# A change to a kernel

A Trainium2 kernel in Tile. Each change is traced through the code before it is run; then its result is given, and at the end why.

## The inputs

From the reference program:

~~~python
D_MODEL = 1024
BATCH = 1
SEQ = 512
DEPTH = 2
CHUNK = 64
HEAD_DIM = 64
N_HEADS_A = 8
N_IDX_HEADS = 8
D_IDX = 64
TOPK_MAX = 256
Q_BLOCK = 128
N_HEADS_B = 8
N_PAST_CHUNKS = 8
BAND = (N_PAST_CHUNKS + 1) * CHUNK
REL_LO = -(CHUNK - 1)
REL_HI = 256
N_REL = REL_HI - REL_LO + 1
ROT_DIM = HEAD_DIM // 4
ROPE_THETA = 500000.0
D_FF = -(-8 * D_MODEL // (3 * 256)) * 256
EPS = 1e-6
W_A = N_HEADS_A * HEAD_DIM
W_B = N_HEADS_B * HEAD_DIM
INDEX_SCALE = (D_IDX ** -0.5) * (N_IDX_HEADS ** -0.5)
IN_SIZES = (W_A, HEAD_DIM, HEAD_DIM, N_IDX_HEADS * D_IDX, D_IDX, N_IDX_HEADS,
            W_B, W_B, W_B, D_MODEL, D_MODEL)
D_IN = sum(IN_SIZES)
kernel_name = 'chunk_causal_hybrid_dsa_band_attention_block'
_drawn_inputs = setup_inputs
def setup_inputs(seed: int = 0) -> dict:
    key = jax.random.key(seed)
    ks = jax.random.split(key, 20)
    f32 = jnp.float32
    D = D_MODEL
    nrm = lambda k, shape, scale: jax.random.normal(k, shape, f32) * scale
    x = nrm(ks[0], (BATCH, SEQ, D), 1.0)
    c = nrm(ks[1], (BATCH, D), 1.0)
    offset = jax.random.randint(ks[2], (BATCH, 1), 0, 4096, dtype=jnp.int32)
    positions = (offset + jnp.arange(SEQ, dtype=jnp.int32)[None, :]).astype(jnp.int32)
    return {
        'x': x,
        'c': c,
        'positions': positions,
        'w_ada': nrm(ks[3], (DEPTH, D, 6 * D), 0.5 * D ** -0.5),
        'b_ada': nrm(ks[4], (DEPTH, 6 * D), 0.02),
        'g_mix': 1.0 + nrm(ks[5], (DEPTH, D), 0.02),
        'w_in': nrm(ks[6], (DEPTH, D, D_IN), D ** -0.5),
        'b_in': nrm(ks[7], (DEPTH, D_IN), 0.02),
        'qn_a': 1.0 + nrm(ks[8], (DEPTH, HEAD_DIM), 0.02),
        'kn_a': 1.0 + nrm(ks[9], (DEPTH, HEAD_DIM), 0.02),
        'qn_b': 1.0 + nrm(ks[10], (DEPTH, HEAD_DIM), 0.02),
        'kn_b': 1.0 + nrm(ks[11], (DEPTH, HEAD_DIM), 0.02),
        'rel_bias': nrm(ks[12], (DEPTH, N_HEADS_B, N_REL), 0.1),
        'w_oa': nrm(ks[13], (DEPTH, W_A, D), W_A ** -0.5),
        'w_ob': nrm(ks[14], (DEPTH, W_B, D), W_B ** -0.5),
        'w_out': nrm(ks[15], (DEPTH, D, D), D ** -0.5),
        'g_ffn': 1.0 + nrm(ks[16], (DEPTH, D), 0.02),
        'w_gu': nrm(ks[17], (DEPTH, D, 2 * D_FF), D ** -0.5),
        'w_down': nrm(ks[18], (DEPTH, D_FF, D), D_FF ** -0.5),
    }
def setup_inputs(seed=0):
    import zlib
    import numpy as np
    out = dict(_drawn_inputs(seed))
    spreads = {}
    factors = {'g_mix': 8.0,
     'b_in': 6.628,
     'qn_a': 8.0,
     'kn_a': 8.0,
     'qn_b': 8.0,
     'kn_b': 8.0,
     'rel_bias': 8.0,
     'g_ffn': 6.64}
    for name, (base, spread) in spreads.items():
        noise = np.random.default_rng([zlib.crc32(name.encode()), seed]).standard_normal(out[name].shape)
        drawn = base * np.exp(spread * noise) if base else spread * noise
        out[name] = jnp.asarray(drawn.astype(out[name].dtype))
    for name, factor in factors.items():
        out[name] = (out[name] * factor).astype(out[name].dtype)
    return out
~~~

## The kernel

This version passes the check below. Parts that the changes do not touch are left out, as marked.

~~~python
import bisect
import heapq
from contextlib import ExitStack
import numpy as np
import concourse.bass as bass
import concourse.tile as tile
from concourse import mybir
from concourse._compat import with_exitstack
F32 = mybir.dt.float32
F32R = mybir.dt.float32r
I32 = mybir.dt.int32
AF = mybir.ActivationFunctionType
OP = mybir.AluOpType
# ... lines 14 to 17 left out
KC = D // 128
TB = L // 128
# ... lines 20 to 36 left out
PE_ADA = (8, 9, 10)
CONC = (0, 1)
PAIRED = (1,)
EARLY_GATE = True
# ... lines 41 to 51 stand in the diff
        pass
def weave(main, side, ratio, lead=0.0):
    done, spent, due = False, 0.0, lead
    for cost in main:
        spent += cost
        while not done and spent >= due:
            step = next(side, None)
            if step is None:
# ... lines 60 to 92 left out
    shape = []
# ... lines 94 to 106 left out
    def bitcast(self, dt):
        return View(self.tile, self.v, self.how + (("bitcast", (dt,), {}),))
# ... lines 109 to 133 left out
class StandIn(View):
    def __init__(self, pool, shape, dt, name, tag, bufs, psum):
        shape = tuple(shape)
        if shape not in GEOM:
            GEOM[shape] = np.empty(shape, np.int8)
        self.base = GEOM[shape]
        self.F = self.base.size // shape[0]
        super().__init__(self, self.base, ())
        self.pool, self.args, self.kw = pool, (list(shape), dt), dict(name=name)
# ... lines 143 to 148 stand in the diff
        if self.made is None:
            self.made = self.pool.tile(*self.args, **self.kw)
        return self.made
class Node:
    __slots__ = ("i", "eng", "calls", "busy", "lat", "pred", "after", "succ", "port", "kind", "nbytes", "rank", "start", "left",
                 "ready", "done", "hold", "gap")
class Program:
    def __init__(self, nc):
        self.nodes, self.slots, self.open, self.last = [], {}, None, None
        self.kept, self.idle, self.far, self.hold, self.gap = {}, False, False, 0.0, 0.0
        self.eng = {"PE": nc.tensor, "DVE": nc.vector, "ACT": nc.scalar, "POOL": nc.gpsimd, "SP": nc.sync}
    def pool(self, pool, psum=False):
        return StandInPool(self, pool, psum)
# ... lines 162 to 170 left out
        n.pred, n.after, n.succ, n.port, n.kind, n.nbytes = set(), set(), [], False, "", 0
        n.hold, n.gap = self.hold, self.gap
# ... lines 173 to 180 left out
    def add(self, eng, method, args, kw):
# ... lines 182 to 187 left out
        n.calls.append((method, args, kw))
        writes = [args[0]] if isinstance(args[0], View) else []
        reads = [a for a in args[1:] if isinstance(a, View)]
        for k, a in kw.items():
            if isinstance(a, View):
                (writes if k == "accum_out" else reads).append(a)
        busy, lat, port = cost(eng, method, writes, reads, args, kw)
        n.lat = n.busy + lat
        n.busy += busy
        n.port |= port
        if method == "dma_start":
            w = (writes + reads)[0]
# ... lines 200 to 206 stand in the diff
        if eng == "PE" and kw.get("tile_position") is not None:
            n.kind = "tiled"
        for a in reads:
            self.touch(n, a, False)
        for a in writes:
            self.touch(n, a, True)
    def touch(self, n, a, write):
        t = a.tile
        box = a.box()
        if not t.users or t.users[-1] != n.i:
            t.users.append(n.i)
# ... lines 218 to 229 left out
    def order(self):
# ... lines 231 to 240 left out
        for tiles in self.slots.values():
            used = [t for t in tiles if t.users]
            for k, t in enumerate(used):
                w = AHEAD.get(t.tag, 1)
# ... lines 245 to 247 left out
        for n in nodes:
            if n.eng == "SP":
                if n.kind == "copy":
# ... lines 251 to 257 stand in the diff
            for t in tiles:
                for x in t.users:
                    ends.setdefault(x, []).append(t)
        spaces = {key: [(0.0, s) for s in range(tiles[0].bufs)] for key, tiles in self.slots.items()}
        for n in nodes:
            n.after -= n.pred
            assert all(p < n.i for p in n.pred | n.after)
            n.left, n.ready = len(n.pred) + len(n.after), n.hold
            for p in n.pred:
                nodes[p].succ.append((n.i, True))
            for p in n.after:
                nodes[p].succ.append((n.i, False))
# ... lines 270 to 277 left out
        sums = [[nodes[x] for x in t.users] for tiles in self.slots.values() for t in tiles if t.tag == "wa"]
        sums = [u for u in sums if len(u) == 2 and u[1].eng == "DVE"]
# ... lines 280 to 286 left out
        kind = ""
# ... lines 288 to 292 left out
        while len(out) < len(nodes):
# ... lines 294 to 300 left out
            for e in self.eng:
# ... lines 302 to 328 left out
                if e == "PE":
# ... lines 330 to 333 left out
                    kind = n.kind
# ... lines 335 to 352 left out
                for s, data in n.succ:
# ... lines 354 to 360 left out
                    m.ready = max(m.ready, r)
                    m.left -= 1
                    if not m.left:
                        heapq.heappush(coming, (m.ready, s))
        return out
    def issue(self):
        def real(a):
            return a.real() if isinstance(a, View) else a
        for i in self.order():
            n = self.nodes[i]
            e = self.eng[n.eng]
# ... lines 372 to 378 stand in the diff
    n = max(a.free() for a in writes + reads)
    if method == "dma_start":
        return (0.5 if eng == "SP" else 1.2), 2.2, False
    if eng == "PE":
# ... lines 383 to 385 left out
        if kw.get("tile_position") is not None:
# ... lines 387 to 390 left out
    on_psum = any(a.tile.psum for a in reads)
    half = 0.11 if on_psum and writes and writes[0].v.shape[0] == 64 else 0.0
# ... lines 393 to 408 left out
    elif method in ("tensor_scalar", "tensor_copy", "memset"):
# ... lines 410 to 435 left out
class StandInPool:
    def __init__(self, program, pool, psum):
        self.program, self.pool, self.psum = program, pool, psum
    def tile(self, shape, dt, name=None, tag=None, bufs=1):
        t = StandIn(self.pool, shape, dt, name, tag, bufs, self.psum)
        if tag is not None:
            same = self.program.slots.setdefault((id(self.pool), tag), [])
            t.key = (id(self.pool), tag)
            same.append(t)
        return t
@with_exitstack
def trunk(ctx, tc, xT_d, cT_d, pos_d, wada_d, wadaT_d, cols_d, wmisc_d, wy_d, bmisc_d, by_d, wg_d, qk16_d, relb_d, wo_d, wout_d,
          wgu_d, wdn_d, out_d):
    nc = tc.nc
    prog = Program(nc)
    V, S, G, T, Q = (prog.engine(e) for e in ("DVE", "ACT", "POOL", "PE", "SP"))
    const = ctx.enter_context(tc.tile_pool(name="const", bufs=1))
    wts = ctx.enter_context(tc.tile_pool(name="wts", bufs=3))
    work = ctx.enter_context(tc.tile_pool(name="work", bufs=2))
    small = ctx.enter_context(tc.tile_pool(name="small", bufs=4))
# ... lines 456 to 461 stand in the diff
    PAIRS = ("kA", "kB")
    UB = {"qA": 8, "kA": 1, "kB": 4, "qB": 4, "vb": 4, "sx": TUNE["sx"], "pt": 8, "wk": 3, "yo": 8}
    PB = {"pj": 4, "s": 2, "t": 1, "y": 1}
    def unit(tag, dt=F32):
        return work.tile([128, 512], dt, name="u_" + tag, tag=tag, bufs=UB[tag])
    def unit2(tag, dt=F32):
        return work.tile([128, 2, 512], dt, name="u_" + tag, tag=tag, bufs=UB[tag])
    def two(tag, dt=F32):
# ... lines 470 to 472 left out
        return unit(tag, dt), unit(tag, dt)
    def unit4(dt=F32):
        return work.tile([128, TB, 512], dt, name="u_z", tag="z", bufs=1)
    def ps(tag):
        return psum.tile([128, 512], F32, name="p_" + tag, tag=tag, bufs=PB[tag])
# ... lines 478 to 482 left out
    def sm(tag, w, bufs=4):
        return small.tile([128, w], F32, name="s_" + tag, tag=tag, bufs=bufs)
    HALF = (slice(0, 256), slice(256, 512))
# ... lines 486 to 498 left out
    G.affine_select(idn, idn, pattern=[[1, 128]], compare_op=OP.is_equal, fill=0.0, base=0, channel_multiplier=-1)
# ... lines 500 to 509 left out
        prog.gap = 1.4 if a == 2 else 0.0
# ... lines 511 to 516 left out
        prog.idle = True
        for _ in range(n):
            T.matmul(p[:, 0:128], idn, a[:, 0:128], start=True, stop=True)
        prog.idle = False
# ... lines 521 to 547 left out
        G.tensor_tensor(cs, cs, cs, op=OP.mult)
# ... lines 549 to 565 left out
        V.tensor_scalar(i, r.bitcast(I32), 1, None, op0=OP.logical_shift_right)
        V.tensor_scalar(y.bitcast(I32), i, -1.0, RSQRT_SEED, op0=OP.mult, op1=OP.add)
        for _ in range(3):
# ... lines 569 to 573 left out
    def ada(l, blocks, ws=None):
        for i, b in enumerate(blocks):
            if ws is None:
                w = wts.tile([128, 1024], F32, name="w_ada", tag="wa", bufs=2)
            else:
                w = ws[i]
            Q.dma_start(w, wada_d[l, b])
            V.tensor_tensor_reduce(w, w, cb, 1.0, col(l, "bada")[:, b:b + 1], op0=OP.mult, op1=OP.add,
                                   accum_out=mod[l][:, b:b + 1])
# ... lines 583 to 588 stand in the diff
    apart = [False, 0]
    pace = [0.0, 0.0]
    def queue_ada(l, blocks):
        pending.extend((l, b) for b in blocks)
    def flush_ada(l, last):
        while any(x == (l, last) for x in pending):
            a, b = pending.pop(0)
            ada(a, [b])
    def tick():
        pace[1] = pace[1] + pace[0] if pending else 0.0
        while pending and pace[1] >= 1.0:
            pace[1] -= 1.0
            a, b = pending.pop(0)
            ada(a, [b])
    def operand():
        t = wts.tile([128, 2, 1024], F32R, name="w_hl", tag="w2", bufs=WB["w2"])
# ... lines 605 to 613 stand in the diff
            G.dma_start(hi[:, :n], src)
            S.activation(lo[:, :n], hi[:, :n].bitcast(F32), AF.Copy, scale=-1.0)
            G.dma_start(lo[:, :n], src, accum_op=OP.add)
            return hi, lo
        raw = wts.tile([128, 1024], F32, name="w_raw", tag="wr", bufs=WB["wr"])
        Q.dma_start(raw[:, :n], src)
        hi, lo = operand()
        S.activation(hi[:, :n], raw[:, :n], AF.Copy)
        if pool is None:
            pool = mode[0]
        e = G if pool and nw[0] % pool == pool - 1 else V
        nw[0] += 1
        e.tensor_tensor(lo[:, :n], raw[:, :n], hi[:, :n].bitcast(F32), op=OP.subtract)
        return hi, lo
# ... lines 628 to 633 left out
    def norm_tiles():
        return [(work.tile([128, 512], F32R, name="h_hi", tag="hh", bufs=KC),
                 work.tile([128, 512], F32R, name="h_lo", tag="hl", bufs=KC)) for k in range(KC)]
    def norm_gain(l, nm, scn):
        g = sm("g", KC, 2)
        V.scalar_tensor_tensor(g, modcol(l, scn, 0, KC), 1.0, col(l, nm), op0=OP.add, op1=OP.mult)
        return g
    def norm_scale(rb, c):
# ... lines 642 to 652 left out
        S.activation(rb[:, c], pr[:, 0:c.stop - c.start], AF.Copy)
        yield 1.0
    def norm_apply(l, g, shn, rb, hs, ks, c, ts=None, tag="sx"):
        for k in ks:
            hi, lo = hs[k][0][:, c], hs[k][1][:, c]
            t = unit(tag)[:, 0:c.stop - c.start] if ts is None else ts[k][:, c]
            V.scalar_tensor_tensor(t, xT[:, k, c], g[:, k:k + 1], rb[:, c], op0=OP.mult, op1=OP.mult)
            S.activation(hi, t, AF.Identity, bias=modcol(l, shn, k))
            V.scalar_tensor_tensor(lo, t, modcol(l, shn, k), hi.bitcast(F32), op0=OP.add, op1=OP.subtract)
    def tblk(h, t):
        return tuple(a[:, t * 128:(t + 1) * 128] for a in h)
    def y_group(hs, l, g, pp, k0=0, k1=4, ts=range(TB), ws=None):
# ... lines 665 to 671 stand in the diff
                hi, lo = ws[kp]
            for j in range(2):
                k = 2 * kp + j
                w = (hi[:, j * 512:(j + 1) * 512], lo[:, j * 512:(j + 1) * 512])
                for t in ts:
                    mm3(pp[t], tblk(hs[k], t), w, k == 0, k == KC - 1)
                    yield 0.65
    def misc_group(hs, l, pm, k0=0, k1=2, ts=range(TB), ws=None):
        for kp in range(k0, k1):
            if kp not in ws:
                ws[kp] = weights(wmisc_d[l, :, kp * 800:(kp + 1) * 800], 800)
            w = ws[kp][0].both
            for j in range(4):
                k = 4 * kp + j
                c = slice(j * 200, (j + 1) * 200)
                for t in ts:
                    xh, xl = tblk(hs[k], t)
                    parts = [(pm[t][:, 0:400], xh, w[:, :, c]), (pm[t][:, 0:200], xl, w[:, 0, c])]
# ... lines 690 to 693 left out
    def x_block(w, hs, p, cost=0.65):
        n = len(hs)
        for k in range(n):
            mm3(p, w[k] if isinstance(w, list) else tuple(a[:, k * 128:(k + 1) * 128] for a in w), hs[k], k == 0, k == n - 1)
            yield cost
    def weights_in(src, n, homes):
        raw = wts.tile([128, 1024], F32, name="w_raw", tag="wr", bufs=WB["wr"])
        Q.dma_start(raw[:, :n], src)
        parts = []
        for o, tag in zip(range(0, n, 512), homes):
            c = slice(0, min(512, n - o))
            hi, lo = (work.tile([128, 512], F32R, name=t, tag=t, bufs=2) for t in tag) if "relw" in tag else two(tag[0], F32R)
# ... lines 706 to 709 left out
    def bias(src, off, n):
        b = work.tile([128, 512], F32, name="bias", tag="bias", bufs=1)[:, 0:n]
        Q.dma_start(b, bass.AP(tensor=src.tensor, offset=src.offset + off, ap=[[0, 128], [1, n]]))
        return b
    def rope(z, n, cg, sg, e):
        sh = [128, TB, n, 16]
        a, b = (unit("sx")[:, 0:TB * n * 16].rearrange("p (t h d) -> p t h d", t=TB, h=n) for _ in range(2))
# ... lines 717 to 719 left out
                            sg[:, :, None, 8 * j:8 * j + 8].to_broadcast([128, TB, n, 8]), op=OP.mult)
        e.tensor_tensor(a, z16, cg[:, :, None, :].to_broadcast(sh), op=OP.mult)
        e.tensor_tensor(z16, a, b, op=OP.add)
# ... lines 723 to 728 stand in the diff
            sq = unit("sx")
            S.activation(sq, z[:, t, :], AF.Square)
            V.tensor_reduce(r[:, t * H:(t + 1) * H], sq.rearrange("p (h d) -> p h d", h=H), axis=AX.X, op=OP.add)
        r = rsqrt_sum(r, TB * H)
        return r.rearrange("p (t h) -> p t h", t=TB)
    def q_stacks(z, heads, tag, out, cost, off=0):
        for i in range(0, len(heads), 2):
            p = bank("s")
            with prog.atom():
                for t in range(TB):
                    T.transpose(p[:, t * 128:(t + 1) * 128], z[:, t, off + i * 64:off + (i + 2) * 64], idn)
            halves = (slice(0, 64), slice(64, 128))
# ... lines 741 to 747 left out
    def k_dup(zs, tag, out, key, cost, colm=None):
# ... lines 749 to 752 left out
        both = unit2(tag, F32R)
        hi, lo = both[:, 0, :], both[:, 1, :]
# ... lines 755 to 772 left out
    def attend(l, pairs, qs, ks, vs, add, scale, tag, out, lag, more=None, items=None, vcol=None):
# ... lines 774 to 777 left out
        def pt_place(pr, qb, j):
            key, at = {0: (("a", j), 384), 1: ("b", 256 * j), 2: (("a", j), 0), 3: (("c", j), 0)}[qb]
# ... lines 780 to 782 left out
        for i in range(len(items) + lag + TUNE["av"][l] + 1):
            if i < len(items):
# ... lines 785 to 791 left out
                bias = add(h, qb)
                if qb == 0:
                    V.tensor_tensor(s[:, :n], p[:, n:2 * n], bias, op=OP.add)
                    bias = s[:, :n]
# ... lines 796 to 808 left out
            if late and i >= late[0][0] + TUNE["av"][l]:
                pr = late.pop(0)[1]
                both = ((pr - 1, ps("y")), (pr, ps("pj"))) if more else ((pr, ps("y")),)
# ... lines 812 to 829 left out
            if lag <= i < len(items) + lag:
# ... lines 831 to 833 left out
                pt = bank("t")
# ... lines 835 to 842 left out
    def scaled_tiles():
        return [unit("pt") for _ in range(KC - 1)] + [work.tile([128, 512], F32, name="relw", tag="relw", bufs=TUNE["relw"])]
    hs = norm_tiles()
    rb = unit("pt")
    hy = scaled_tiles() if 0 in PAIRED else None
    g0 = sm("g0", KC, 1)
# ... lines 849 to 851 left out
    def ada_load(k):
        tag = "yo" if k % 2 else "kB"
        for j, b in enumerate((8 + k, k)):
            if k == 0 or j == 0:
                blk[b] = two(tag)
                src = wadaT_d[PE_ADA.index(b)] if b in PE_ADA else wada_d[0, b]
# ... lines 858 to 863 left out
    both = const.tile([128, 1], F32, name="both")
# ... lines 865 to 867 left out
        ws = blk.pop(b)
# ... lines 869 to 876 left out
        elif b in PE_ADA:
# ... lines 878 to 905 left out
    def raw_load(src, n):
        raw = wts.tile([128, 1024], F32, name="w_raw", tag="wr", bufs=WB["wr"])
        Q.dma_start(raw[:, :n], src)
        return raw
    def split(raw, n, tag=None, part=1024):
# ... lines 911 to 914 left out
        elif tag is None:
            both = operand()
# ... lines 917 to 956 left out
    prog.hold = TUNE["hold_p"]
    V.tensor_copy(posr, pos)
    prog.hold = 0.0
# ... lines 960 to 964 left out
    V.tensor_scalar(turns, ang, INV_2PI, MAGIC, op0=OP.mult, op1=OP.add)
# ... lines 966 to 970 left out
    S.activation(cs, ang, AF.Sin, scale=0.5)
# ... lines 972 to 976 left out
    pp = [ps(t) for t in ("s", "s", "t", "y")]
    for k in range(KC):
        hi, lo = hs[k]
# ... lines 980 to 1007 left out
        for t in range(TB):
            xh, xl = tblk(hs[k], t)
            if t in CONC:
                parts = [(pm[t], xh, w[:, :, c]), (pm[t][:, 0:200], xl, w[:, 0, c])]
            else:
                parts = [(pm[t], xh, w[:, 0, c]), (pm[t], xh, w[:, 1, c]), (pm[t], xl, w[:, 0, c])]
            first = k == 0 and (t in CONC or t % 2 == 0)
# ... lines 1015 to 1026 left out
    for l in range(DEPTH):
        qk16 = qk16t[:, l]
        bgh = sm("bgh", 16, 1)
        prog.hold = 0.0 if l else TUNE["hold_c"]
# ... lines 1031 to 1044 left out
        prog.hold = 0.0
# ... lines 1046 to 1055 left out
        Q.dma_start(bm, bass.AP(tensor=bmisc_d.tensor, offset=bmisc_d.offset + l * 200, ap=[[0, 128], [1, 200]]))
# ... lines 1057 to 1112 left out
        def normalised(half, z):
            r = head_scale(z)
            kds = []
            for t in range(TB):
                kd = unit("yo")
# ... lines 1118 to 1121 left out
                for h in range(4, 8):
                    S.activation(z3[:, h, :], z3[:, h, :], AF.Copy, scale=r[:, t, h:h + 1])
                kds.append(kd)
            kq[half] = z, kds
        def kq_group(half):
            pp = [ps("pj") for _ in range(TB)]
# ... lines 1128 to 1136 stand in the diff
        if l in PAIRED:
            V.tensor_tensor(vcol, col(l, "bv"), col(l, "bkq"), op=OP.add)
        fa, fb = [], []
        def pair_operands():
            dsh = sm("dsh", 4, 1)
            V.tensor_tensor(dsh, modcol(l, "sh_m", 4, 4), modcol(l, "sh_m", 0, 4), op=OP.subtract)
            for k in range(4):
# ... lines 1144 to 1152 left out
                S.activation(hi[:, HALF[1]], y[:, HALF[1]], AF.Copy)
                V.tensor_tensor(lo[:, HALF[1]], y[:, HALF[1]], hi[:, HALF[1]].bitcast(F32), op=OP.subtract)
                fb.append((hi, lo))
                hi, lo = unit("yo", F32R), unit("yo", F32R)
                S.activation(hi, x, AF.Copy)
                S.activation(lo, hi.bitcast(F32), AF.Copy, scale=-1.0)
                G.dma_start(lo, x, accum_op=OP.add)
                fa.append((hi, lo))
            for k in range(4):
                y, (hi, lo) = hy[k + 4], fb[k]
                S.activation(hi[:, HALF[0]], y[:, HALF[0]], AF.Copy)
                S.activation(lo[:, HALF[0]], hi[:, HALF[0]].bitcast(F32), AF.Copy, scale=-1.0)
# ... lines 1165 to 1212 stand in the diff
                        mm3(pp[t], lhs(j, t), ws[j], start and j == 0, j == 3, skip_group_check=True)
                        yield 0.65
# ... lines 1215 to 1251 stand in the diff
        def rel(h):
            if h in (2, 3):
                w = unit("qA")
            elif h < 6:
                w = work.tile([128, 512], F32, name="relw", tag="relw", bufs=TUNE["relw"])
# ... lines 1257 to 1260 left out
            prog.far = True
            Q.dma_start(w, relb_d[l, h])
            prog.far = False
# ... lines 1264 to 1274 left out
        def branch_b(half):
            heads = list(range(4 * half, 4 * half + 4))
# ... lines 1277 to 1281 left out
            yield from attend(l, [heads[0:2], heads[2:4]], qbs, kbs, lambda h, c: vb[c][:, 64 * h:64 * h + 64], add,
                              lambda h, qb: -1.0, "yo", yb, TUNE["lag_b"][l],
                              vcol=[vcol[:, 2 * half + i:2 * half + i + 1] for i in range(2)] if l in PAIRED else None)
        qa = {}
        def qa_group():
            pp = [ps("pj") for _ in range(TB)]
# ... lines 1288 to 1296 stand in the diff
            rope(z.rearrange("p t (h d) -> p t h d", h=H), H, tabs[0][0], tabs[0][1], V)
            qa["z"], qa["r"] = z, rn
        ka, qs = {}, {}
        def stacks_a():
            dup(0)
            yield from k_dup(dups(0), "kA", ka, 0, TUNE["st_a"][l], colA)
            while "z" not in qa:
                yield 0.3
            yield from q_stacks(qa["z"], list(range(H)), "kB", qs, TUNE["st_a"][l])
        def branch_a():
            yield from attend(l, [(2 * i, 2 * i + 1) for i in range(4)], qs, {h: ka[0] for h in range(H)},
# ... lines 1308 to 1310 left out
                              lambda: work.tile([128, 512], F32, name="relw", tag="relw", bufs=TUNE["relw"]),
                              [(pr, qb, j) for p in (0, 2) for qb in range(TB) for pr in (p, p + 1) for j in range(2)])
        mB, ta = [], [acc] if l == 0 and EARLY_GATE else []
        def out_b():
            spare[0] = True
            for n in range(8):
                if n % 2 == 0:
                    wo = weights(wo_d[l, 1, n // 2], 1024)
                p = ps("pj")
                yield from x_block(tuple(a[:, (n % 2) * 512:(n % 2 + 1) * 512] for a in wo), yb, p)
                m = unit("qB" if n < 4 else "vb")
                S.activation(m, p, AF.Copy)
                mB.append(m)
        def gate(which, ns):
            spare[0] = True
            for n in ns:
# ... lines 1327 to 1333 stand in the diff
                    V.scalar_tensor_tensor(mB[n], tg, 1.0, mB[n], op0=OP.add, op1=OP.mult)
                else:
                    ta.append(tg)
        def vb_group():
            pp = [ps("pj") for _ in range(TB)]
            yield from y_group(hs, l, 3, pp)
            b = bias(by_d, l * 2560 + 1536, 512)
            vb.extend(unit("vb") for _ in range(TB))
            y_evac(pp, b, vb)
        def first():
            if l not in PAIRED:
                yield from kq_group(0)
                yield from vb_group()
                return
            z = unit4()
            vb.extend(unit("vb") for _ in range(TB))
            yield from pair_group(1, 3, z, vb)
            normalised(0, z)
        if l in PAIRED:
            pair_operands()
        g2, g3 = TUNE["g2"][l], TUNE["g3"][l]
# ... lines 1355 to 1365 left out
        apart[0] = False
# ... lines 1367 to 1372 left out
        for n in range(8):
            if n % 2 == 0:
                wo = weights(wo_d[l, 0, n // 2], 1024)
            p2 = ps("pj")
            run(x_block(tuple(a[:, (n % 2) * 512:(n % 2 + 1) * 512] for a in wo), ya, p2))
# ... lines 1378 to 1380 left out
            hi, lo = (mu[2 * n], mu[2 * n + 1]) if mu[2 * n] is not None else two("kB" if n < 4 else "qB", F32R)
            S.activation(hi, m, AF.Copy, scale=0.5)
            V.scalar_tensor_tensor(lo, m, 0.5, hi.bitcast(F32), op0=OP.mult, op1=OP.subtract)
            mg.append((hi, lo))
        def residual(p, n, c, gt):
            V.scalar_tensor_tensor(xT[:, n, c], p, modcol(l, gt, n), xT[:, n, c], op0=OP.mult, op1=OP.add)
        def split(hi, lo, x):
# ... lines 1388 to 1394 stand in the diff
            residual(p, n, FULL, "gt_m")
            sumsq(n)
        ws = {5: weights(wout_d[l, 5], 1024, 0)}
        for n, homes in ((6, (("pt", "pt"), ("pt", "pt"))), (7, (("kA", "kA"), ("relw", "relw")))):
# ... lines 1399 to 1401 left out
        hs = norm_tiles()
        rb = unit("pt")
        def out_half(c):
            for n in (5, 6, 7):
                p = ps("pj")[:, 0:256]
                yield from x_block(ws[n], [(a[:, c], b[:, c]) for a, b in mg], p, 0.33)
                residual(p, n, c, "gt_m")
                sumsq(n, c)
        def norm_half(g, shn, c, ks=range(KC)):
            yield from norm_scale(rb, c)
            norm_apply(l, g, shn, rb, hs, ks, c, hx)
        hx = [unit("qA") for _ in range(KC)]
        run(out_half(HALF[0]))
# ... lines 1415 to 1420 stand in the diff
        aa = []
        def a_tiles(f):
            if len(aa) == f:
                tags = names[2 * f:2 * f + 2]
                aa.append(two(tags[0], F32R) if tags[0] == tags[1] else tuple(unit(t, F32R) for t in tags))
            return aa[f]
        def gate_up(fs, c):
            n = c.stop - c.start
            hc = [(a[:, c], b[:, c]) for a, b in hs]
            for f in fs:
                if f not in wgu:
                    wgu[f] = weights(wgu_d[l, f], 1024)
                p = ps("pj")[:, 0:n]
# ... lines 1434 to 1445 left out
        b11, b21, b22 = ([(a[:, c], b[:, c]) for a, b in hs[k:k + 4]] for k, c in ((0, HALF[0]), (4, HALF[0]), (4, HALF[1])))
        t1, t2, t3, t4 = [], [], [], []
        def fast_operands():
# ... lines 1449 to 1451 left out
            for k in range(4):
# ... lines 1453 to 1459 left out
                for x, (u, v) in ((a, (t1, t3)), (b, (t4, t2))):
                    hi, lo = (unit(tags.pop(0), F32R) for _ in range(2))
                    S.activation(hi, x, AF.Copy)
                    if len(t1) + len(t2) >= 6:
                        V.tensor_tensor(lo, x, hi.bitcast(F32), op=OP.subtract)
                    else:
                        S.activation(lo, hi.bitcast(F32), AF.Copy, scale=-1.0)
                        G.dma_start(lo, x, accum_op=OP.add)
                    u.append((hi[:, HALF[0]], lo[:, HALF[0]]))
                    v.append((hi[:, HALF[1]], lo[:, HALF[1]]))
# ... lines 1470 to 1475 stand in the diff
            Q.dma_start(wu, wgu_d[l, FC + f])
            A, B = slice(0, 512), slice(512, 1024)
            w0 = operand()
            split(w0[0][:, A], w0[1][:, A], wg[:, A])
            s3 = work.tile([128, 512], F32, name="bias", tag="bias", bufs=1)
# ... lines 1481 to 1484 left out
            w1 = operand()
# ... lines 1486 to 1490 left out
            w3 = tuple(work.tile([128, 512], F32R, name="relw", tag="relw", bufs=2) for _ in range(2)) if f % 2 else two("kA", F32R)
            split(*w3, wg[:, B])
            def product(p, w, o, x, start):
                for j in range(4):
                    mm3(p, tuple(a[:, o + j * 128:o + (j + 1) * 128] for a in w), x[j], start and j == 0, j == 3,
                        skip_group_check=True)
# ... lines 1497 to 1526 left out
        def down(n, c, ws, f0, f1, home=None):
            p = ps("pj")[:, 0:c.stop - c.start]
            m = 8 if f0 == 0 else 7
            for i, c0 in enumerate(range(f0, f1, m)):
                if i * m == len(ws):
                    src = wdn_d[l, n, :, c0 * 128:(c0 + m) * 128]
# ... lines 1533 to 1549 left out
        def down_operands():
            homes = ["hh", "hl"] * 8 + ["pt"] * 8 + ["kA"] * 2 + ["yo"] * 2
            def home():
# ... lines 1553 to 1569 left out
        def down_fast(n):
            w = KH * 128
            ga, gb = (wts.tile([128, 1024], F32, name="w_raw", tag="wr", bufs=WB["wr"])[:, 0:w] for _ in range(2))
# ... lines 1573 to 1576 left out
            def parts(x):
                hi, lo = (t[:, 0:w] for t in operand())
                split(hi, lo, x)
                return [(hi[:, j:j + 128], lo[:, j:j + 128]) for j in range(0, w, 128)]
# ... lines 1581 to 1588 left out
            def product(p, ws, x, start=True):
                for j in range(KH):
                    mm3(p, ws[j], x[j], start and j == 0, j == KH - 1, skip_group_check=True)
            lower = [[(h[:, HALF[i]], o[:, HALF[i]]) for h, o in aa[f:f + KH]] for f, i in
                     ((FS, 0), (FS + KH, 0), (FS + KH, 1))]
            b11, b21, b22 = lower
# ... lines 1595 to 1620 left out
            product(re, parts(gb), b22)
            residual(re, n, HALF[1], "gt_f")
            if l == DEPTH - 1:
                Q.dma_start(out_d[:, n + 1, :], xT[:, n + 1, :])
                for h in HALF:
                    Q.dma_start(out_d[:, n, h], xT[:, n, h])
            else:
                sumsq(n)
                sumsq(n + 1)
        pace[0] = len(pending) / 53.6
        for f in range(3, FS):
# ... lines 1632 to 1641 stand in the diff
        for n in pairs:
            down_fast(n)
        for n in range(pairs[-1] + 2, 7 if l + 1 == DEPTH else 6):
            run(down(n, FULL, [], FS, FC))
        if l + 1 < DEPTH:
            flush_ada(l + 1, 15)
            g = norm_gain(l + 1, "gmix", "sc_m")
            hs_next, rb = norm_tiles(), unit("pt")
            hy = scaled_tiles() if l + 1 in PAIRED else None
        ws, w6 = [], []
# ... lines 1652 to 1659 left out
        hs, l0 = hs_next, l
# ... lines 1661 to 1664 left out
        pp = [ps("pj") for _ in range(TB)]
# ... lines 1666 to 1715 left out
def kernel(**inputs):
# ... lines 1717 to 1720 left out
    args = [nc.dram_tensor(f"in_{k}", arrays[k].shape, mybir.dt.from_np(arrays[k].dtype), kind="ExternalInput").ap()
# ... lines 1722 to 1728 left out
~~~

## The check

Each version is built for the chip and then run in the instruction-level simulator with its race detector on. The run must end, and the outputs must be finite and agree with the reference within bounds. A version can fail by a data race, a semaphore race, a deadlock, NaN or inf, wrong values, a read of memory that it has not written, or a refusal by the build. The simulator fills memory that was never written with NaN and refuses most reads of bytes that still belong to an earlier tile. Tile gives a tile its slot at its first write; tiles of one tag take their slots in the order in which the code first writes them, while other ready work may be reordered; a deadlock over slots is found when the kernel is built.

## Change 1, to the kernel above

~~~diff
--- before.py
+++ after.py
@@ -41,11 +41,11 @@
 ADA_ORDER = ("sh_m", "sc_m", "gt_m", "sh_f", "sc_f", "gt_f")
 TUNE = {
     "r1": [2.457, 2.666], "l1": [6.778, 5.112], "r2": [0.571, 1.214], "l2": [1.07, 1.1], "r3": [2.13, 1.539],
-    "l3": [3.46, 5.943], "r4": [1.3, 1.3], "l4": [20.0, 12.2], "lag_a": [3, 4], "lag_b": [3, 2], "av": [2, 2], "g2": [3, 0],
+    "l3": [3.46, 5.943], "r4": [1.3, 1.3], "l4": [20.0, 12.2], "lag_a": [3, 4], "lag_b": [3, 2], "av": [2, 2], "g2": [3, 1],
     "st_i": [0.836, 1.128], "st_b": [0.92, 0.673], "st_a": [0.839, 1.198], "topk": [0.842, 0.691], "s": [0.107, 0.174],
     "warm": [2, 3, 5, 4], "warm_c": 3, "warm2": 0, "hold_c": 20.0, "hold_p": 15.6, "ada3": 1.109, "ada4": 1.22,
     "ada5": 1.305, "ada_ffn": 53.622, "wr": 3, "w2": 3, "relw": 2, "sx": 4, "spare_s": 2, "spare_t": 2, "pool_mix": 0,
-    "pool_ffn": 0, "n1": 2.185, "n2": 2.4, "n3": 2.505, "n4": 2.196, "nb": 0.715, "ada_rank": 0.5, "kq": 3, "g3": [3, 6],
+    "pool_ffn": 0, "n1": 2.185, "n2": 2.4, "n3": 2.505, "n4": 2.196, "nb": 0.715, "ada_rank": 0.5, "kq": 3, "gp": 2, "hold_a": 0.0, "late1": 0, "late4": 0, "ch": 5, "g3": [3, 6],
 }
 def run(gen):
     for _ in gen:
@@ -143,6 +143,7 @@
         if tag is not None:
             pass
         self.tag, self.bufs, self.psum, self.made = tag, bufs, psum, None
+        self.dram = name is not None and name.startswith("dram")
         self.seen = []
         self.users = []
     def get(self):
@@ -200,7 +201,9 @@
             n.nbytes = 4 * w.v.size
             if w.tile.tag == "wa":
                 n.kind = "ada"
-            elif reads:
+            elif any(a.tile.dram for a in writes):
+                n.kind = "spill"
+            elif any(not a.tile.dram for a in reads):
                 n.kind = "copy"
             elif self.far:
                 n.kind = "far"
@@ -251,7 +254,7 @@
                     continue
                 if len(loads) >= EARLY:
                     n.after.add(loads[-EARLY])
-                if n.kind != "ada":
+                if n.kind not in ("ada", "spill"):
                     loads.append(n.i)
         ends = {}
         for tiles in self.slots.values():
@@ -372,7 +375,7 @@
             for method, args, kw in n.calls:
                 getattr(e, method)(*[real(a) for a in args], **{k: real(a) for k, a in kw.items()})
 HOP, MARGIN, COLD, EARLIEST = 0.06, 0.25, 6.5, 20.0
-AHEAD = {}
+AHEAD = {"wa": 10}
 LATE = {"ada": 3.2, "far": 4.0}
 EARLY = 5
 def cost(eng, method, writes, reads, args, kw):
@@ -456,6 +459,7 @@
     psum = ctx.enter_context(tc.tile_pool(name="psum", bufs=1, space=bass.MemoryType.PSUM))
     const, wts, work, small = (prog.pool(p) for p in (const, wts, work, small))
     psum = prog.pool(psum, True)
+    dram = prog.pool(ctx.enter_context(tc.tile_pool(name="dram", bufs=1, space=bass.MemoryType.DRAM)))
     ctx.enter_context(tc.manual_schedule(engines={mybir.EngineType.PE, mybir.EngineType.DVE, mybir.EngineType.Activation,
                                                   mybir.EngineType.Pool, mybir.EngineType.SP}))
     WB = {"wr": TUNE["wr"], "w2": TUNE["w2"]}
@@ -583,6 +587,44 @@
     def modcol(l, nm, k, n=1):
         b = ADA_ORDER.index(nm) * 8 + k
         return mod[l][:, b:b + n]
+    sums, chores = {}, []
+    def queue_sums(l, g0, g1):
+        store = dram.tile([128, 2, 4, 1024], F32, name=f"dram{l}{g0}", tag=f"dram{l}{g0}", bufs=1)
+        def make(i, k, first, second):
+            d = sums[l, g0, i, k] = store[:, k, i, :]
+            Q.dma_start(d, first())
+            G.dma_start(d, second(), accum_op=OP.add)
+        for k in range(2):
+            b11, b12, b21, b22 = (wy_d[l, g, j + k] for g, j in ((g0, 0), (g1, 0), (g0, 2), (g1, 2)))
+            for i, u, v in ((0, lambda b=b11: b, lambda b=b12: b), (2, lambda b=b12: b, lambda b=b22: b),
+                            (1, lambda b=b22: b, lambda k=k: sums[l, g0, 0, k]),
+                            (3, lambda b=b21: b, lambda k=k: sums[l, g0, 1, k])):
+                chores.append(lambda a=(i, k, u, v): make(*a))
+    ready = {}
+    def queue_parts(key, src):
+        def make(i):
+            if not i:
+                ready[key] = [dram.tile([128, 2, 512], F32, name=f"dram{key}{j}", tag=f"dram{key}{j}", bufs=1) for j in range(2)]
+            c = slice(512 * i, 512 * i + 512)
+            w = wts.tile([128, 2, 512], F32R, name="parts", tag="wa", bufs=2)
+            G.dma_start(w[:, 0, :], src()[:, c])
+            S.activation(w[:, 1, :], w[:, 0, :].bitcast(F32), AF.Copy, scale=-1.0)
+            G.dma_start(w[:, 1, :], src()[:, c], accum_op=OP.add)
+            Q.dma_start(ready[key][i], w.bitcast(F32))
+        for i in range(2):
+            chores.append(lambda i=i: make(i))
+    def parts_of(key):
+        tick()
+        t = operand()
+        for i in range(2):
+            Q.dma_start(t[0].both[:, :, 512 * i:512 * i + 512].bitcast(F32), ready[key][i])
+        return t
+    def any_weights(key, src, *a):
+        return parts_of(key) if key in ready else weights(src, 1024, *a)
+    def chore(n):
+        for c in chores[:n]:
+            c()
+        del chores[:n]
     nw = [0]
     mode = [TUNE["pool_mix"]]
     pending = []
@@ -605,9 +647,9 @@
         hi, lo = t[:, 0, :], t[:, 1, :]
         hi.both = t
         return hi, lo
-    def weights(src, n, pool=None):
+    def weights(src, n, pool=None, plain=False):
         tick()
-        if apart[0]:
+        if apart[0] and not plain:
             apart[1] += 1
             own = apart[1] % 4 < 3
             hi, lo = operand() if own else (wts.tile([128, 1024], F32R, name=n, tag="wr", bufs=3) for n in ("w_hi", "w_lo"))
@@ -665,7 +707,7 @@
         spare[0] = False
         for kp in range(k0, k1):
             if ws is None or kp not in ws:
-                hi, lo = weights(wy_d[l, g, kp], 1024)
+                hi, lo = any_weights(f"y{l}{g}{kp}", wy_d[l, g, kp])
                 if ws is not None:
                     ws[kp] = hi, lo
             else:
@@ -723,6 +765,11 @@
     def y_evac(pp, b, dst):
         for t in range(TB):
             V.tensor_tensor(dst[t], pp[t], b, op=OP.add)
+    def y_late(pp, l, g, z):
+        for t in range(TB):
+            S.activation(z[:, t, :], pp[t], AF.Copy)
+            G.dma_start(z[:, t, :], bass.AP(tensor=by_d.tensor, offset=by_d.offset + l * 2560 + 512 * g,
+                                            ap=[[0, 128], [1, 512]]), accum_op=OP.add)
     def head_scale(z):
         r = sm("hr", TB * H, 1)
         for t in range(TB):
@@ -1128,9 +1175,12 @@
             yield from y_group(hs, l, 1 + half, pp, 0, TUNE["kq"] if half and l in PAIRED else 0)
             apart[0] = half == 1
             yield from y_group(hs, l, 1 + half, pp, TUNE["kq"] if half and l in PAIRED else 0)
-            b = bias(by_d, l * 2560 + 512 * (1 + half), 512)
             z = unit4()
-            y_evac(pp, b, [z[:, t, :] for t in range(TB)])
+            if half and l in PAIRED and TUNE["late1"]:
+                y_late(pp, l, 1 + half, z)
+            else:
+                b = bias(by_d, l * 2560 + 512 * (1 + half), 512)
+                y_evac(pp, b, [z[:, t, :] for t in range(TB)])
             normalised(half, z)
         kq, vb, yb, ya = {}, [], [], []
         vcol = sm("vcol", 4, 1)
@@ -1165,48 +1215,16 @@
                 G.dma_start(lo[:, HALF[0]], y[:, HALF[0]], accum_op=OP.add)
         def pair_group(g0, g1, z, v):
             spare[0] = False
-            def raw(g, k, home):
-                if home == "qB":
-                    x = [unit(home), unit(home)]
-                elif home == "relw":
-                    x = [work.tile([128, 512], F32, name="relw", tag="relw", bufs=TUNE["relw"]) for _ in range(2)]
-                else:
-                    x = wts.tile([128, 1024], F32, name="w_raw", tag=home, bufs=WB.get(home, 2))
-                    x = [x[:, 0:512], x[:, 512:1024]]
-                    if home == "wr":
-                        Q.dma_start(x[0].tile, wy_d[l, g, k])
-                        return x
-                for i in range(2):
-                    Q.dma_start(x[i], wy_d[l, g, k, :, i * 512:(i + 1) * 512])
-                return x
-            def parts(xs):
-                ws = []
-                for x in xs:
-                    hi, lo = operand()
-                    for o, u in zip((0, 512), x):
-                        S.activation(hi[:, o:o + 512], u, AF.Copy)
-                        V.tensor_tensor(lo[:, o:o + 512], u, hi[:, o:o + 512].bitcast(F32), op=OP.subtract)
-                        ws.append((hi[:, o:o + 512], lo[:, o:o + 512]))
-                return ws
-            def added(xs, g, k0):
-                for k, x in enumerate(xs):
-                    for i, u in enumerate(x):
-                        G.dma_start(u, wy_d[l, g, k0 + k, :, i * 512:(i + 1) * 512], accum_op=OP.add)
-            def apart_parts(g, k0):
+            def parts(src):
                 ws = []
                 for k in range(2):
-                    for i in range(2):
-                        hi, lo = unit("pt", F32R), unit("pt", F32R)
-                        src = wy_d[l, g, k0 + k, :, i * 512:(i + 1) * 512]
-                        G.dma_start(hi, src)
-                        S.activation(lo, hi.bitcast(F32), AF.Copy, scale=-1.0)
-                        G.dma_start(lo, src, accum_op=OP.add)
-                        ws.append((hi, lo))
+                    hi, lo = weights(src(k), 1024)
+                    ws += [(hi[:, o:o + 512], lo[:, o:o + 512]) for o in (0, 512)]
                 return ws
-            def combine(xs, ys, op):
-                for x, y in zip(xs, ys):
-                    for u, v in zip(x, y):
-                        V.tensor_tensor(u, u, v, op=op)
+            def block(g, k0):
+                return parts(lambda k: wy_d[l, g, k0 + k])
+            def added(i):
+                return parts(lambda k: sums[l, g0, i, k])
             def product(pp, lhs, ws, start=True):
                 for j in range(4):
                     for t in range(2):
@@ -1215,37 +1233,28 @@
             def of(xs, k0, t0):
                 return lambda j, t: tblk(xs[k0 + j], t0 + t)
             r1, r2 = [ps("pj") for _ in range(2)], [ps("pj") for _ in range(2)]
-            b11 = [raw(g0, 0, "wr"), raw(g0, 1, "wr")]
-            b12 = [raw(g1, 0, "qB"), raw(g1, 1, "qB")]
-            added(b12, g0, 0)
-            b22 = [raw(g1, 2, "wr"), raw(g1, 3, "relw")]
             b = bias(by_d, l * 2560 + 512 * g0, 512)
-            yield from product(r1, of(hs, 0, 0), parts(b11))
+            yield from product(r1, of(hs, 0, 0), block(g0, 0))
             for t in range(2):
                 V.tensor_tensor(v[t], r1[t], b, op=OP.add)
-            r4 = [ps("t"), ps("y")]
-            yield from product(r4, of(fb, 0, 2), parts(b12))
-            combine(b12, b22, OP.add)
-            yield from product(r2, of(fa, 0, 0), parts(b12))
+            yield from product(r2, of(fa, 0, 0), added(1))
             for t in range(2):
                 V.tensor_tensor(v[t], v[t], r2[t], op=OP.subtract)
-            for x, y in zip(b11, b12):
-                for u, w in zip(x, y):
-                    V.tensor_tensor(u, w, u, op=OP.subtract)
             r3 = [ps("pj") for _ in range(2)]
-            yield from product(r3, of(fa, 0, 2), parts(b11))
+            yield from product(r3, of(fa, 0, 2), added(2))
             for t in range(2):
                 V.tensor_tensor(v[2 + t], v[t], r3[t], op=OP.add)
-            w21 = apart_parts(g0, 2)
-            added(b12, g0, 2)
-            yield from product(r1, of(hs, 4, 0), w21, False)
+            yield from product(r1, of(hs, 4, 0), block(g0, 2), False)
             for t in range(2):
                 V.tensor_tensor(z[:, t, :], r1[t], b, op=OP.add)
+            r4 = [ps("t"), ps("y")]
+            yield from product(r4, of(fb, 0, 2), added(0))
+            for t in range(2):
                 V.tensor_tensor(v[2 + t], r4[t], v[2 + t], op=OP.subtract)
-            yield from product(r3, of(hs, 4, 2), parts(b12), False)
+            yield from product(r3, of(hs, 4, 2), added(3), False)
             for t in range(2):
                 V.tensor_tensor(z[:, 2 + t, :], r3[t], v[t], op=OP.add)
-            yield from product(r4, of(fb, 0, 0), parts(b22), False)
+            yield from product(r4, of(fb, 0, 0), block(g1, 2), False)
             for t in range(2):
                 V.tensor_tensor(v[t], r4[t], v[t], op=OP.subtract)
         last = []
@@ -1288,9 +1297,12 @@
             yield from y_group(hs, l, 4, pp)
             while l in PAIRED and len(qbs) < H:
                 yield 0.3
-            b = bias(by_d, l * 2560 + 2048, 512)
             z = unit4()
-            y_evac(pp, b, [z[:, t, :] for t in range(TB)])
+            if l in PAIRED and TUNE["late4"]:
+                y_late(pp, l, 4, z)
+            else:
+                b = bias(by_d, l * 2560 + 2048, 512)
+                y_evac(pp, b, [z[:, t, :] for t in range(TB)])
             r = head_scale(z)
             rn = small.tile([128, TB, H], F32, name="rqn", tag="rqn", bufs=1)
             V.tensor_scalar(rn, r, -1.0, None, op0=OP.mult)
@@ -1327,7 +1339,8 @@
                 if l == which == n == 0 and EARLY_GATE:
                     continue
                 p = ps("pj")
-                yield from x_block(weights(wg_d[l, 8 * which + n], 1024), hs, p)
+                plain = l in PAIRED and which == 0 and n < TUNE["gp"]
+                yield from x_block(any_weights(f"g{l}{8 * which + n}", wg_d[l, 8 * which + n], None, plain), hs, p)
                 tg = unit("sx" if which else "qA")
                 S.activation(tg, p, AF.Tanh, bias=bgh[:, 8 * which + n:8 * which + n + 1], scale=0.5)
                 if which:
@@ -1388,7 +1401,9 @@
             S.activation(hi, x, AF.Copy)
             V.tensor_tensor(lo, x, hi.bitcast(F32), op=OP.subtract)
         apart[0] = False
+        prog.hold = TUNE["hold_a"] if l in PAIRED else 0.0
         flush_ada(l, 23)
+        prog.hold = 0.0
         for n in range(0, 5):
             p = ps("pj")
             run(x_block(weights(wout_d[l, n], 1024), mg, p))
@@ -1415,6 +1430,12 @@
         weave(out_half(HALF[1]), norm_half(g, "sh_f", HALF[0]), 1.0, TUNE["n1"])
         pace[0] = 0.0
         if l + 1 < DEPTH:
+            if l + 1 in PAIRED:
+                queue_sums(l + 1, 1, 3)
+                for k in range(TUNE["kq"], 4):
+                    queue_parts(f"y{l + 1}2{k}", lambda k=k, m=l + 1: wy_d[m, 2, k])
+                for n in range(8):
+                    queue_parts(f"g{l + 1}{n}", lambda n=n, m=l + 1: wg_d[m, n])
             queue_ada(l + 1, [b for k in range(8) for b in (8 + k, k)] + list(range(16, 48)))
         names = [t for t, n in (("kB", 8), ("qB", 4), ("vb", 4), ("qA", 8), ("kB", 8), ("qB", 4),
                                 ("vb", 4), ("wk", 3), ("yo", 1)) for _ in range(n)]
@@ -1470,6 +1491,8 @@
         zt = unit4()
         def gate_up_fast(f):
             tick()
+            if f >= 3 + TUNE["ch"]:
+                chore(2)
             wg = wts.tile([128, 1024], F32, name="w_raw", tag="wr", bufs=WB["wr"])
             wu = zt[:, 2 * (f % 2):2 * (f % 2) + 2, :].rearrange("p a b -> p (a b)")
             Q.dma_start(wg, wgu_d[l, f])
@@ -1632,10 +1655,12 @@
             gate_up_fast(f)
         flush_ada(l, 47)
         for n in range(8):
+            chore(1)
             run(down(n, FULL, [], 0, FS))
         for f in range(FS, FC):
             gate_up_fast(f)
         pairs = ((4,),(4,6))[l]
+        chore(len(chores))
         down_operands()
         for n in range(pairs[0]):
             run(down(n, FULL, [], FS, FC))
~~~

### Trace

1. Hunks in order.
- `TUNE`: `g2[1]` 0 to 1; new `gp`, `hold_a`, `late1`, `late4`, `ch`.
- `StandIn`: a `dram` flag taken from the name.
- `add`: a new kind "spill"; "copy" is kept for reads that are not DRAM tiles.
- `order`: spills stay out of `loads`.
- `AHEAD`: `wa` becomes 10.
- A DRAM pool.
- `queue_sums`, `queue_parts`, `parts_of`, `any_weights`, `chore`: DRAM tiles, tags `wa` and `w2`.
- `weights`: argument `plain`.
- `y_group` and `gate` call `any_weights`.
- `y_late` in two places.
- `pair_group`: operand sums come from DRAM; `r4` is taken later.
- `prog.hold` around `flush_ada`.
- Queueing after layer 0's output half; chore calls in the FFN.

2. New knobs. `late1` and `late4` are 0, so `y_late` never runs and the bias path stays. `hold_a` is 0.0, and the hold is set back to 0.0. `plain` needs `l in PAIRED`, thus l = 1 and which = 0; there every gate key is in `ready` if step 5 holds, so it has no effect.

3. Kinds. For `Q.dma_start(out_d[...], xT[...])`, `args[0]` is no View and the read is SBUF, so the kind is still "copy". `Q.dma_start(d, first())` writes a DRAM tile: "spill". `Q.dma_start(raw[:, :n], src)` with `src` a View of `store`: no DRAM write and no read outside DRAM, so it is an ordinary load. `name` may be None, and the flag guards that.

4. Are the sums the ones the old code formed? The old `b12` was g1 block 0 plus g0 block 0: S0 = b11+b12, multiplied for r4. Then `combine` added b22: S1 = b11+b12+b22, for r2. Then b11 became S1 − b11 = b12+b22 = S2, for r3. Then b21 was added to S1: S3. The new chores per k run i = 0 (b11, b12), i = 2 (b12, b22), i = 1 (b22, sums 0), i = 3 (b21, sums 1). Each one that reads a sum follows the chore that creates its dictionary entry. `b22` is `wy_d[l, g1, 2 + k]` and `b21` is `wy_d[l, g0, 2 + k]`, as before. The default arguments freeze `b` and `k`. `queue_sums(l + 1, 1, 3)` gives keys (1, 1, i, k), and `pair_group(1, 3, z, vb)` reads `sums[l, g0, i, k]` with l = 1, g0 = 1. Match.

5. Are the keys met? `TUNE["kq"]` is 3, so the y key is `y123`, for l = 1, g = 2, kp = 3; `kq_group(1)` asks `y_group` with 1 + half = 2 and kp 3. Gate keys are g10 to g17; the lookup with which = 1 gives g18, g19, g110 to g115, none of them stored, so those go to `weights`. Tags such as `dramg100` and `dramg110` are distinct, and `dram11` differs from `dramy1230`.

6. Are all chores done before layer 1? The count is 8 + 2 + 8·2 = 26. `chore(2)` starts at f = 3 + 5 = 8, `chore(1)` runs in eight `down` turns, and `chore(len(chores))` stands before `down_operands()` in layer 0. Whatever FS is, none is left. A split of a pair across `chore` calls is harmless: make(0) builds both tiles in `ready`, and make(1) comes later in the list. For l = 1 nothing is queued and the slices are empty.

7. Layout of the prepared parts. `w` is [128, 2, 512], index 0 hi, index 1 lo. hi = rounded source; lo = −hi, then plus source. This is stored in [128, 2, 512], and `parts_of` loads it to `t[0].both[:, :, 512*i:512*i + 512]` of [128, 2, 1024]. `hi.both = t` supplies that attribute. Two loads cover columns 0 to 1023 of both halves, so there are no unwritten bytes.

8. Operand legality. The Trainium skill's DMA page ties cast and accumulate to GpSimd's queue. Fp32 into F32R and both `accum_op` forms are on G. The Q transfers bitcast both ends to F32 or are F32 already, hence no cast. The accumulate writes DRAM from DRAM; the page speaks of accumulates in HBM as well as SBUF. One question: does a builder check want the producer of an F32R operand to be declared F32R? The bytes were rounded when first made. No printed line shows such a check, so this stays a residual risk.

9. Ordering of accumulates. That page warns that two DMAs on one queue are not ordered and that an accumulate loses a write that lands in between. Store slice i is written by Q, then accumulated by G, then, for slices 0 and 1, read by G (i = 1 reads slice 0). All are accesses to one tile of the DRAM pool, recorded by `touch` as write, write, read, and made real through that tile, so Tile places completion waits. i = 1 writes slice [k, 1] while reading [k, 0]: disjoint. In `wa`: G writes hi, S reads it and writes lo, G accumulates on lo, Q reads both; each is a tile dependency.

10. Slots of `wa`. `parts` asks 2·512·4 = 4096 bytes, the same as the ada tile's 1024·4, also bufs=2, so no growth. The `sums` filter in `order` wants exactly two users, the second on DVE; a parts tile has four users, none on DVE, and is skipped. `AHEAD` 10 changes a window whose lines 245 to 247 are left out. A parts tile waits for external weights, its own chain and the spill's `after` on `loads[-EARLY]`, and it ends in that spill, which needs no SBUF slot. An ada tile ends in one DVE reduction. Neither holds a slot while waiting directly for another `wa` tile, so reordering inside the window likely gives no cycle. Real tiles are made at issue, in the order emitted.

11. SP ordering. A spill takes `after` on `loads[-EARLY]`, an earlier index, so the assertion `p < n.i` holds. Leaving spills out of `loads` only removes edges. `parts_of` loads are ordinary loads and depend on spills of lower index.

12. `pair_group` slots. `parts` holds two `w2` operands of three, as the old `parts` did; each `wr` raw tile is now freed after its split instead of being held. PSUM: r1 and r2 take four `pj`; r3 takes two after `v[t] - r2` was written, so four are live. r4 takes `t` and `y` later and is read before its second product. Removed qB, relw and pt tiles go with their readers.

13. `pair_group` arithmetic. v[t] = r1+b, minus r2; v[2+t] = v[t]+r3; r1 accumulates b21 and z[t] = r1+b; v[2+t] = r4 − v[2+t]; r3 accumulates S3 and z[2+t] = r3+v[t]; r4 accumulates b22 and v[t] = r4 − v[t]. Each line equals the old one, with the same reads before overwrite. Continuing with start False after a DVE read keeps the written bits by the skill's PSUM page: VectorE does not alter them, and each bank belongs to one group.

14. `g2[1]` = 1. Its use lies in omitted lines 1355 to 1365. A gate tile takes one `qA` of 8, and layer 0 already runs with 3, so a slot shortage is not indicated by what is printed.

15. Weighing. The riskiest new access is the accumulate chain in `store`, which is ordered through the tile; the chore before `down_operands()` guarantees it is written. What remains are the hidden AHEAD lines, the slots touched by `g2`, and a possible F32R producer check. No fault follows from the printed lines; the forecast is that the version passes.

Verdict before the run: it passes the check (chance of passing: 76 in 100).

### Result

The version passed the check.

## Why change 1 passed

A near version was refused by the build:

~~~text
ValueError: only gpsimd can initiate dmas that cast (dtypes that differ, or float32r to float32r), but attempted to cast in_=AP(tensor=Tile(name='parts_92', shape=VecI64([128, 2, 512]), dtype=dt.float32r, base_partition=0, manual_sbuf_range=None, manual_base_name=None, donated_from=None), offset=0, ap=[[1024, 128], [512, 2], [1, 512]], const_val=None, runtime_checks=(), dep_tracking_offset=None) to out=AP(tensor=Tile(name='dramy1230_5300', shape=VecI64([128, 2, 512]), dtype=dt.float32r, base_partition=0, manual_sbuf_range=None, manual_base_name=None, donated_from=None), offset=0, ap=[[1024, 128], [512, 2], [1, 512]], const_val=None, runtime_checks=(), dep_tracking_offset=None)
[cut]
~~~

From that version to this one:

~~~diff
--- before.py
+++ after.py
@@ -376,5 +376,5 @@
                 getattr(e, method)(*[real(a) for a in args], **{k: real(a) for k, a in kw.items()})
 HOP, MARGIN, COLD, EARLIEST = 0.06, 0.25, 6.5, 20.0
-AHEAD = {}
+AHEAD = {"wa": 10}
 LATE = {"ada": 3.2, "far": 4.0}
 EARLY = 5
@@ -605,11 +605,11 @@
         def make(i):
             if not i:
-                ready[key] = [dram.tile([128, 2, 512], F32R, name=f"dram{key}{j}", tag=f"dram{key}{j}", bufs=1) for j in range(2)]
+                ready[key] = [dram.tile([128, 2, 512], F32, name=f"dram{key}{j}", tag=f"dram{key}{j}", bufs=1) for j in range(2)]
             c = slice(512 * i, 512 * i + 512)
-            w = wts.tile([128, 2, 512], F32R, name="parts", tag="parts", bufs=1)
+            w = wts.tile([128, 2, 512], F32R, name="parts", tag="wa", bufs=2)
             G.dma_start(w[:, 0, :], src()[:, c])
             S.activation(w[:, 1, :], w[:, 0, :].bitcast(F32), AF.Copy, scale=-1.0)
             G.dma_start(w[:, 1, :], src()[:, c], accum_op=OP.add)
-            Q.dma_start(ready[key][i], w)
+            Q.dma_start(ready[key][i], w.bitcast(F32))
         for i in range(2):
             chores.append(lambda i=i: make(i))
@@ -618,5 +618,5 @@
         t = operand()
         for i in range(2):
-            Q.dma_start(t[0].both[:, :, 512 * i:512 * i + 512], ready[key][i])
+            Q.dma_start(t[0].both[:, :, 512 * i:512 * i + 512].bitcast(F32), ready[key][i])
         return t
     def any_weights(key, src, *a):
~~~

The likeliest break was the trip of prepared parts through DRAM on the SP queue. The skill's DMA page says a float32r source is read as float32, so a float32r destination always casts, and a cast needs GpSimd. The near version stored `w` with `Q.dma_start(ready[key][i], w)` into a DRAM tile declared `F32R`. The message names exactly that pair, `parts_92` to `dramy1230_5300`, both `dt.float32r`. The return load into `t[0].both` also had `F32R` at both ends; no message names it, because the build stopped at the store.

Here the DRAM tile is `F32`. The store passes `w.bitcast(F32)` and the load writes `t[0].both[:, :, 512 * i:512 * i + 512].bitcast(F32)`, so each is a plain copy. Transfers that convert or accumulate, such as `G.dma_start(w[:, 0, :], src()[:, c])` and the `accum_op=OP.add` ones, stay on `G`. The values in `w` were already in float32r form, so a bit copy loses nothing. The sums in `store` are `F32` and reach the matmuls through the split in `weights`.

The order of write, accumulate and read on `store` comes from Tile's dependencies on one tile. `chore(len(chores))` before layer 0's `down_operands()` issues every remaining producer before layer 1 reads.

On a chip. No chip run of this version is shown, and a pass in the simulator leaves that open.

The trace in hindsight. The forecast was right. Step 8 decided it: the Q transfers "bitcast both ends to F32 or are F32 already, hence no cast". One sentence of step 11 is too strong: leaving spills out of `loads` does not only remove edges, because `loads[-EARLY]` then names an earlier load, so an edge can move to another target. That target still has a lower index, so the conclusion about the assertion stands. Recounted: 8 sum chores, 2 for `y123` and 16 for the gates make 26; a `parts` tile takes 4096 bytes per partition, like the ada tile; the sums S0 to S3 match the removed code. The pass settles the float32r operand doubt of step 8 for this build, and the doubts about the `AHEAD` window and `g2`. Step 10 rested on left-out lines of `order`, step 14 on left-out uses of `g2`. The near version's tag `parts` with one slot was never refused in the message, so its effect is not run.

To carry over. When float32r tiles are spilled to DRAM and reloaded, check both ends of every transfer on the SP queue: equal float32r types still count as a cast, so view both ends as float32, as here, or issue the transfer from GpSimd.
